# A change to a kernel

A Trainium2 kernel in Tile for eight cores. Each change is traced through the code before it is run; then its result is given, and at the end why.

## The inputs

From the reference program:

~~~python
D_MODEL = 1024
BATCH = 1
SEQ = 1024
DEPTH = 1
N_MIXERS = 3
CHUNK = 64
Q_BLOCK = 128
RMS_EPS = 1e-6
LN_EPS = 1e-5
CONV_WIDTH = D_MODEL
CONV_K = 31
FOX_HEAD_DIM = 64
FOX_HEADS = D_MODEL // FOX_HEAD_DIM
FOX_WIDTH = FOX_HEADS * FOX_HEAD_DIM
SSM_WIDTH = D_MODEL
SSM_GROUP = 16
SSM_GROUPS = SSM_WIDTH // SSM_GROUP
SSM_STATE = 64
DT_MIN = 1e-3
DT_MAX = 1e-1
N_CONV_LAYERS = len(range(0, DEPTH, N_MIXERS))
N_FOX_LAYERS = len(range(1, DEPTH, N_MIXERS))
N_SSM_LAYERS = len(range(2, DEPTH, N_MIXERS))
kernel_name = "interleaved_conv_fox_s5_trunk"
~~~

The reference program's inputs, by name, type and shape, before any split over the cores:

~~~text
x: bfloat16 [1, 1024, 1024]
norm_g: bfloat16 [1, 1024]
a_w_in: bfloat16 [1, 1024, 3072]
a_conv_w: bfloat16 [1, 31, 1024]
a_conv_b: bfloat16 [1, 1024]
a_ln_g: bfloat16 [1, 1024]
a_ln_b: bfloat16 [1, 1024]
a_w_out: bfloat16 [1, 1024, 1024]
b_w_in: bfloat16 [0, 1024, 4112]
b_f_bias: bfloat16 [0, 16]
b_q_norm: bfloat16 [0, 64]
b_k_norm: bfloat16 [0, 64]
b_w_out: bfloat16 [0, 1024, 1024]
c_w_in: bfloat16 [0, 1024, 2048]
c_log_dt: bfloat16 [0, 64]
c_a_re: bfloat16 [0, 64, 64]
c_a_im: bfloat16 [0, 64, 64]
c_b_re: bfloat16 [0, 64, 64, 16]
c_b_im: bfloat16 [0, 64, 64, 16]
c_c_re: bfloat16 [0, 64, 16, 64]
c_c_im: bfloat16 [0, 64, 16, 64]
c_d: bfloat16 [0, 1024]
c_w_glu: bfloat16 [0, 1024, 1024]
c_b_glu: bfloat16 [0, 1024]
c_w_out: bfloat16 [0, 1024, 1024]
~~~

## The kernel

This version passes the check below.

~~~python
from contextlib import ExitStack
import numpy as np
import ml_dtypes
import concourse.bass as bass
from concourse import mybir
from concourse.libnrt import PhysicalAddress, logical_to_physical_core_id, get_dma_mask_from_physical
BF = mybir.dt.bfloat16
F32 = mybir.dt.float32
ACTF = mybir.ActivationFunctionType
ALU = mybir.AluOpType
ET = mybir.EngineType
GROUP = [list(range(8))]
AXES = ("core_a", "core_b", "hbm")
D = 1024
KT = 8
TAPS = 31
PIECES = ((0,), (1,), (2, 3), (4, 5), (6, 7))
ND = 5
NT = 4 * TAPS
RMS_EPS = 1e-6
LN_EPS = 1e-5
def input_shard_spec():
    return {
        "a_conv_w": (None, None, AXES),
        "a_conv_b": (None, AXES),
    }
def const_table():
    ident = np.eye(128, dtype=np.float32)
    sel = np.zeros((128, 2, 8 * ND), np.float32)
    for g in range(4):
        for tap in range(TAPS):
            for half in range(2):
                j = 30 - tap + g + 4 * half
                if j < 8 * ND:
                    sel[g * TAPS + tap, half, j] = 0.5
    chan = np.zeros((128, 16), np.float32)
    chan[np.arange(128), np.arange(128) % 16] = 1.0
    grp = np.zeros((128, 4), np.float32)
    for g in range(4):
        grp[g * TAPS:(g + 1) * TAPS, g] = 1.0
    return np.concatenate([ident, sel.reshape(128, -1), chan, grp], axis=1).astype(ml_dtypes.bfloat16)
def peers(arm):
    node = arm.node_id_4
    me = arm.logical % 8
    base = arm.logical - me
    src = logical_to_physical_core_id(arm.logical, node)
    res = []
    for r in range(8):
        d = logical_to_physical_core_id(base + r, node)
        res.append((PhysicalAddress.from_phys(d, node_id=node), get_dma_mask_from_physical(src, d)))
    return me, res
def near_far(res):
    near = [r for r in range(1, 8) if res[r][1] == 0xffff]
    return near, [r for r in range(1, 8) if r not in near]
def runs(ranks):
    spans = []
    for r in ranks:
        if spans and spans[-1][1] == r:
            spans[-1][1] = r + 1
        else:
            spans.append([r, r + 1])
    return spans
def kernel(tc, ins, outs):
    nc = tc.nc
    out = outs[0][0].rearrange("(s h) k -> s h k", h=8)
    x = ins["x"][0]
    w_in = ins["a_w_in"][0].rearrange("(kt k) n -> k kt n", k=128)
    w_out = ins["a_w_out"][0].rearrange("(b p h) n -> h p b n", b=4, h=2)
    PSUM = bass.MemoryType.PSUM
    ctab = nc.inline_tensor(const_table(), name="ctab")
    V, S, P, T = nc.vector, nc.scalar, nc.gpsimd, nc.tensor
    sync = nc.sync
    with ExitStack() as stack:
        p = stack.enter_context(tc.tile_pool(name="s", bufs=1))
        pm = stack.enter_context(tc.tile_pool(name="pm", bufs=6, space=PSUM))
        pgate = stack.enter_context(tc.tile_pool(name="pgate", bufs=2, space=PSUM))
        stack.enter_context(tc.manual_schedule(engines={ET.PE, ET.Activation, ET.DVE, ET.SP, ET.Pool}))
        def bank(name, shape, dt=F32):
            return pm.tile(shape, dt, tag="m", name=name)
        def sb(name, shape, dt=BF):
            return p.tile(shape, dt, name=name)
        pid = P.partition_id()
        xo = sb("xo", [128, D])
        wab = sb("wab", [128, KT, 2, 128])
        wg = sb("wg", [128, KT, D])
        wo = sb("wo", [128, 8, D])
        xres = sb("xres", [128, D])
        ct = sb("ct", [128, 128 + 16 * ND + 16 + 4])
        par = sb("par", [8, 128])
        cw = sb("cw", [128, 128])
        rows = sb("rows", [1, 2, D])
        lnb = sb("lnb", [1, D])
        lng = sb("lng", [128, D])
        lngp = sb("lngp", [128, 2, 8, 64])
        for arm in tc.SwitchCoreId([ET.SP], n=128):
            me = arm.logical % 8
            sync.dma_start(out=xo[:, 0:512], in_=x[me * 128:me * 128 + 128, 0:512])
            sync.dma_start(out=xo[:, 512:1024], in_=x[me * 128:me * 128 + 128, 512:1024])
            sync.dma_start(out=ct[:], in_=ctab[:, :])
            sync.dma_start(out=par[:], in_=ins["norm_g"][0].rearrange("(r c) -> r c", r=8))
            sync.dma_start(out=wab[:, :, 0, :], in_=w_in[:, :, me * 128:me * 128 + 128])
            sync.dma_start(out=wab[:, :, 1, :], in_=w_in[:, :, D + me * 128:D + me * 128 + 128])
        for g in range(4):
            P.dma_start(out=cw[g * TAPS:(g + 1) * TAPS, :], in_=ins["a_conv_w"][0])
        sync.dma_start(out=rows[0:1, 0, 0:128], in_=ins["a_conv_b"][0:1, :])
        sync.dma_start(out=lnb[:], in_=ins["a_ln_b"][0:1, :])
        S.preload_act_table_set("silu_and_others")
        ident = ct[:, 0:128]
        sel = ct[:, 128:128 + 16 * ND].rearrange("p (h j) -> p h j", h=2)
        chan = ct[:, 128 + 16 * ND:144 + 16 * ND]
        hn = [sb(f"hn{i}", [128, 8, 16, len(q), 8]) for i, q in enumerate(PIECES)]
        recv = [sb(f"recv{h}", [128, 8, 64]) for h in range(2)]
        G = sb("G", [128, 8, D])
        cc = stack.enter_context(tc.collective(replica_groups=GROUP, shared_outs=[t[:] for t in hn + recv + [G]], sems=15))
        ones = sb("ones", [1, 128])
        V.memset(ones[:], 1.0)
        mhalf = sb("mhalf", [128, 1], F32)
        V.memset(mhalf[:], -0.5)
        uT = [sb(f"uT{h}", [128, 4, 132]) for h in range(2)]
        for h in range(2):
            V.memset(uT[h][:, :, 0:4], 0.0)
        grp = sb("grp", [128, 4], F32)
        ss = sb("ss", [128, 2], F32)
        sq = sb("sq", [128, D])
        S.activation(out=sq[:, 0:512], in_=xo[:, 0:512], func=ACTF.Square, scale=D ** -0.5, accum_out=ss[:, 0:1])
        V.scalar_tensor_tensor(out=sq[:, 512:], in0=xo[:, 512:], scalar=1.0 / D, in1=xo[:, 512:], op0=ALU.mult, op1=ALU.mult,
                               accum_out=ss[:, 1:2])
        V.tensor_copy(grp[:], ct[:, 144 + 16 * ND:])
        rs = sb("rs", [128, 1], F32)
        V.tensor_scalar(out=rs[:], in0=ss[:, 0:1], scalar1=ss[:, 1:2], scalar2=RMS_EPS, op0=ALU.add, op1=ALU.add)
        rr = sb("rr", [128, 1], F32)
        P.tensor_tensor(out=rr[:], in0=rs[:], in1=mhalf[:], op=ALU.pow)
        warm = pgate.tile([128, 4, 128], F32, tag="g", name="warm")
        def warm_up(n):
            for _ in range(n):
                T.matmul(warm[:, 0, :], lhsT=ident, rhs=ident, start=True, stop=True)
        parT = pgate.tile([128, 8], BF, tag="g", name="parT")
        warm_up(8)
        T.transpose(parT[:], par[:], ident[0:8, 0:8])
        prm = sb("prm", [128, 8], F32)
        V.tensor_copy(prm[:], parT[:])
        dg = sb("dg", [128, 128])
        V.tensor_scalar(out=dg[:], in0=ident, scalar1=rr[:], scalar2=None, op0=ALU.mult)
        bd = sb("bd", [128, KT, 4, 16])
        def block_diag(g):
            V.tensor_scalar(out=bd[0:NT, :, g, :], in0=cw[0:NT, :].rearrange("p (c m) -> p m c", m=8),
                            scalar1=grp[0:NT, g:g + 1], scalar2=None, op0=ALU.mult)
        for g in range(3):
            block_diag(g)
        warm_up(4)
        hno = [sb(f"hno{i}", [128, 16, len(q), 8]) for i, q in enumerate(PIECES)]
        xT = [bank(f"xT{i}", [128, len(q), 128]) for i, q in enumerate(PIECES)]
        for i, q in enumerate(PIECES):
            for t, kt in enumerate(q):
                T.matmul(xT[i][:, t, :], lhsT=xo[:, kt * 128:(kt + 1) * 128], rhs=dg[:], start=True, stop=True)
        for i, q in enumerate(PIECES):
            for t, kt in enumerate(q):
                src = xT[i][:, t, :].rearrange("k (s h) -> k s h", h=8)
                g = prm[:, kt:kt + 1]
                if i % 2 == 0:
                    S.activation(out=hno[i][:, :, t, :], in_=src, func=ACTF.Copy, scale=g)
                else:
                    V.tensor_scalar(out=hno[i][:, :, t, :], in0=src, scalar1=g, scalar2=None, op0=ALU.mult)
        for i in range(len(PIECES)):
            inc = cc.remote_dma_broadcast_einops(
                hn[i][:].rearrange("k r s t h -> k r (s t h)"), hno[i][:].rearrange("k s t h -> k (s t h)"),
                remote_sem=cc.sems[i], repeat="R P F -> S P R F")
            cc.wait_inc(cc.sems[i], inc, acquire=[hn[i][:]])
        block_diag(3)
        for t in (wg[:, 0, 0:1], wo[:, 0, 0:1], wo[:, 4, 0:1], xres[:, 0:1], lng[:, 0:1]):
            V.tensor_copy(t, hno[3][:, 0, 1, 0:1])
        warm_up(14)
        tps = pgate.tile([128, KT, 8 * ND], F32, tag="g", name="tps")
        for b in range(KT):
            for half in range(2):
                T.matmul(tps[64 * half:64 * half + 64, b, :], lhsT=bd[0:NT, b].rearrange("p g c -> p (g c)"),
                         rhs=sel[0:NT, half, :], start=True, stop=True)
        toep = sb("toep", [128, KT * ND, 8])
        V.tensor_copy(toep[:].rearrange("p a b -> p (a b)"), tps[:].rearrange("p a b -> p (a b)"))
        for i in range(8):
            sync.dma_start(out=wg[:, i, :], in_=w_in[:, i, 2 * D:3 * D])
        for arm in tc.SwitchCoreId([ET.SP], n=128):
            me = arm.logical % 8
            sync.dma_start(out=xres[:], in_=x.rearrange("(s h) k -> h s k", h=8)[me])
        sync.dma_start(out=lng[:], in_=ins["a_ln_g"][0:1, :].broadcast_to([128, D]))
        def load_wo(n):
            for h in range(2):
                sync.dma_start(out=wo[:, 4 * h:4 * h + 4, n * 256:(n + 1) * 256], in_=w_out[h, :, :, n * 256:(n + 1) * 256])
        load_wo(0)
        th = [sb(f"th{h}", [128, 8, 64]) for h in range(2)]
        u = [sb(f"u{h}", [128, 8, 64]) for h in range(2)]
        send = [sb(f"send{h}", [128, 8, 64]) for h in range(2)]
        sgT = [sb(f"sgT{h}", [128, 4, 128]) for h in range(2)]
        gx = sb("gx", [128, KT, 128])
        st = sb("st", [128, 2, 6], F32)
        mv = sb("mv", [128, 2], F32)
        y = [sb(f"y{n}", [128, 256]) for n in range(4)]
        z = [[bank(f"z{h}{j}", [128, 4, 128]) for j in range(2)] for h in range(2)]
        def send_cols(dst, src, sem):
            inc = cc.remote_dma_broadcast_einops(dst[:], src[:], remote_sem=cc.sems[sem], rearrange="R P S F -> S P R F")
            cc.wait_inc(cc.sems[sem], inc, acquire=[dst[:]])
        def in_proj(h, i, phs=range(8)):
            for ph in phs:
                for t, kt in enumerate(PIECES[i]):
                    T.matmul(z[h][ph // 4][:, ph % 4], lhsT=hn[i][:, :, :, t, ph].rearrange("k r s -> k (r s)"),
                             rhs=wab[:, kt].rearrange("k a (c h) -> k h a c", h=2)[:, h],
                             start=(kt == 0 and ph % 4 == 0), stop=(kt == 7), skip_group_check=True)
        zg = [pgate.tile([128, 4, 128], F32, tag="g", name=f"zg{j}") for j in range(2)]
        def gate(h):
            for kt in range(KT):
                for b in range(4):
                    T.matmul(zg[h][:, b, :], lhsT=wg[:, kt, :].rearrange("k (b p h) -> k b h p", b=4, h=2)[:, b, h], rhs=gx[:, kt, :],
                             start=(kt == 0 and b == 0), stop=(kt == KT - 1), skip_group_check=True)
        def u_half(h):
            for j in range(2):
                ph = slice(4 * j, 4 * j + 4)
                S.activation(out=th[h][:, ph], in_=z[h][j][:, :, 64:], func=ACTF.Tanh, scale=0.5)
                V.scalar_tensor_tensor(out=u[h][:, ph], in0=th[h][:, ph], scalar=1.0, in1=z[h][j][:, :, 0:64], op0=ALU.add, op1=ALU.mult)
        def u_transpose(h):
            pt = [bank(f"pt{h}{j}", [128, 2, 128], BF) for j in range(2)]
            for b in range(4):
                T.transpose(pt[b // 2][:, b % 2, :], u[h][:].rearrange("p h (c b) -> p (h c) b", b=4)[:, :, b], ident)
            S.copy(uT[h][:, 0:2, 4:], pt[0][:])
            V.tensor_copy(uT[h][:, 2:4, 4:], pt[1][:])
        cv = [None, None]
        def conv(h, bs):
            if bs[0] == 0:
                conv_start(h)
            for b in bs:
                for d in range(ND):
                    T.matmul(cv[h][b // 2][:, b % 2].rearrange("p c h -> p (c h)"), lhsT=uT[h][:, b, 4 - d:132 - d],
                             rhs=W[:, (2 * b + h) * ND + d].rearrange("p c h -> p (c h)"),
                             start=False, stop=(d == ND - 1), skip_group_check=True)
        def conv_start(h):
            cv[h] = [bank(f"cv{h}{j}", [128, 2, 16, 8]) for j in range(2)]
            for b2 in range(2):
                T.matmul(cv[h][b2][:].rearrange("p b c h -> p (b c h)"), lhsT=ones[:],
                         rhs=cbr[0:1, h, 2 * b2:2 * b2 + 2].rearrange("o b c h -> o (b c h)"),
                         start=True, stop=False, skip_group_check=True)
        def conv_out(h):
            dst = send[h][:].rearrange("p h (c b) -> p h c b", b=4)
            for j in range(2):
                o, i = dst[:, :, :, 2 * j:2 * j + 2], cv[h][j][:].rearrange("p b c h -> p h c b")
                if j == 0:
                    V.tensor_copy(o, i)
                else:
                    S.copy(o, i)
            send_cols(recv[h], send[h], 5 + h)
        for h in range(2):
            in_proj(h, 0)
        W = sb("W", [128, KT * ND, 16, 8])
        def gather_phase(i):
            q = PIECES[i]
            P.tensor_copy(gx[:, q[0]:q[-1] + 1, :], hn[i][:, :, :, :, bass.ds(pid, 1)].rearrange("k r s t o -> k t (r s o)"))
        for i in range(3):
            gather_phase(i)
        for i in range(2):
            (V if i == 0 else P).tensor_tensor(
                out=W[:, 20 * i:20 * i + 20], in0=toep[:, 20 * i:20 * i + 20, None, :].broadcast_to([128, 20, 16, 8]),
                in1=chan[:, None, :, None].broadcast_to([128, 20, 16, 8]), op=ALU.mult)
        cbr = sb("cbr", [1, 2, 4, 16, 8])
        for h in range(2):
            V.tensor_copy(cbr[0:1, h], rows[0:1, 0, 0:128].rearrange("o (c b h) -> o h b c", b=4, h=2)[:, h, :, :, None].broadcast_to([1, 4, 16, 8]))
        P.tensor_copy(rows[0:1, 1, :].rearrange("o (h r c) -> o h r c", h=2, r=8),
                      lnb[:].rearrange("o (r c h) -> o h r c", r=8, h=2))
        gather_phase(3)
        gather_phase(4)
        for i in range(1, 3):
            for h in range(2):
                in_proj(h, i)
        in_proj(0, 3)
        in_proj(0, 4)
        u_half(0)
        in_proj(1, 3)
        in_proj(1, 4, range(4))
        u_transpose(0)
        in_proj(1, 4, range(4, 8))
        u_half(1)
        conv(0, range(2))
        u_transpose(1)
        conv(0, range(2, 4))
        conv_out(0)
        conv(1, range(4))
        conv_out(1)
        for n in range(1, 4):
            for t in (wo[:, 0, n * 256:n * 256 + 1], wo[:, 4, n * 256:n * 256 + 1]):
                P.tensor_copy(t, send[1][:, 0, 0:1])
            load_wo(n)
        for h in range(2):
            gate(h)
            S.activation(out=sgT[h][:], in_=zg[h][:], func=ACTF.Silu)
        V.tensor_copy(lngp[:], lng[:].rearrange("p (r c h) -> p h r c", r=8, h=2))
        for h in range(2):
            V.bn_stats(st[:, h, :], recv[h][:].rearrange("p r c -> p (r c)"))
        V.bn_aggr(mv[:], st[:].rearrange("p a b -> p (a b)"))
        ve = sb("ve", [128, 1], F32)
        V.tensor_scalar(out=ve[:], in0=mv[:, 1:2], scalar1=LN_EPS, scalar2=None, op0=ALU.add)
        lr = sb("lr", [128, 1], F32)
        P.tensor_tensor(out=lr[:], in0=ve[:], in1=mhalf[:], op=ALU.pow)
        nt = [bank(f"nt{h}", [128, 4, 128]) for h in range(2)]
        for h in range(2):
            for b in range(4):
                T.matmul(nt[h][:, b, :], lhsT=rows[0:1, 1, (4 * h + b) * 128:(4 * h + b + 1) * 128], rhs=ones[:],
                         start=(b == 0), stop=False, skip_group_check=True)
        xg = [sb(f"xg{h}", [128, 8, 64]) for h in range(2)]
        dl = sb("dl", [128, 128])
        sv = [sb(f"sv{h}", [128, 4, 128]) for h in range(2)]
        vT = [sb(f"vT{h}", [128, 4, 128]) for h in range(2)]
        warm2 = bank("warm2", [128, 4, 128])
        def warm_late(n):
            for _ in range(n):
                T.matmul(warm2[:, 0, :], lhsT=ident, rhs=ident, start=True, stop=True)
        warm_late(10)
        for h in range(2):
            V.scalar_tensor_tensor(out=xg[h][:], in0=recv[h][:], scalar=mv[:, 0:1], in1=lngp[:, h], op0=ALU.subtract, op1=ALU.mult)
            if h == 0:
                V.tensor_scalar(out=dl[:], in0=ident, scalar1=lr[:], scalar2=None, op0=ALU.mult)
            for b in range(4):
                T.matmul(nt[h][:, b, :], lhsT=xg[h][:, 2 * b:2 * b + 2, :].rearrange("p r c -> p (r c)"), rhs=dl[:],
                         start=False, stop=True, skip_group_check=True)
            warm_late(6)
            S.activation(out=sv[h][:], in_=nt[h][:], func=ACTF.Silu)
        for h in range(2):
            V.tensor_tensor(out=vT[h][:], in0=sv[h][:], in1=sgT[h][:], op=ALU.mult)
        yp = [bank(f"yp{n}", [128, 256]) for n in range(4)]
        def out_proj(ms, n):
            for m in ms:
                T.matmul(yp[n][:], lhsT=vT[m // 4][:, m % 4, :], rhs=wo[:, m, n * 256:(n + 1) * 256], start=(m == 0), stop=(m == 7))
        lo, hi = range(4), range(4, 8)
        for ms, n in ((lo, 0), (lo, 1), (hi, 0), (hi, 1), (lo, 2), (hi, 2), (lo, 3), (hi, 3)):
            out_proj(ms, n)
        for n in range(4):
            V.tensor_tensor(out=y[n][:], in0=yp[n][:], in1=xres[:, n * 256:(n + 1) * 256], op=ALU.add)
        for arm in tc.SwitchCoreId([ET.Pool], n=128):
            me, res = peers(arm)
            dst, mask = res[0]
            near, far = near_far(res)
            for n in range(4):
                if me != 0:
                    cc.remote_dma(G[:, me, n * 256:(n + 1) * 256], y[n][:], remote_sem=cc.sems[(7 if mask == 0xffff else 11) + n],
                                  pid=dst.pnc, routing_id=dst.rid, dma_engine_mask=mask)
                else:
                    for grp_, sem in ((near, 7), (far, 11)):
                        cc.wait_inc(cc.sems[sem + n], sum(bin(res[r][1]).count("1") for r in grp_),
                                    acquire=[G[:, r, n * 256:(n + 1) * 256] for r in grp_])
        for arm in tc.SwitchCoreId([ET.SP, ET.Activation], n=128):
            me, res = peers(arm)
            if me == 0:
                near, far = near_far(res)
                for n in range(4):
                    S.dma_start(out=out[:, 0, n * 256:(n + 1) * 256], in_=y[n][:])
                for kind, n in ((1, 0), (2, 0), (1, 1), (2, 1), (1, 2), (2, 2), (1, 3), (2, 3)):
                    cols = slice(n * 256, (n + 1) * 256)
                    for a, b in runs(near if kind == 1 else far):
                        sync.dma_start(out=out[:, a:b, cols], in_=G[:, a:b, cols])
~~~

## The check

Each version is built for the chip and then run in the instruction-level simulator with its race detector on. The run must end, and the outputs must be finite and agree with the reference within bounds. A version can fail by a data race, a semaphore race, a deadlock, NaN or inf, wrong values, a read of memory that it has not written, or a refusal by the build. The simulator fills memory that was never written with NaN and refuses most reads of bytes that still belong to an earlier tile. Tile gives a tile its slot at its first write; tiles of one tag take their slots in the order in which the code first writes them, while other ready work may be reordered; a deadlock over slots is found when the kernel is built.

## Change 1, to the kernel above

~~~diff
--- before.py
+++ after.py
@@ -98,10 +98,9 @@
             sync.dma_start(out=xo[:, 512:1024], in_=x[me * 128:me * 128 + 128, 512:1024])
             sync.dma_start(out=ct[:], in_=ctab[:, :])
             sync.dma_start(out=par[:], in_=ins["norm_g"][0].rearrange("(r c) -> r c", r=8))
+            sync.dma_start(out=cw[0:NT, :].rearrange("(g t) c -> g t c", g=4), in_=ins["a_conv_w"][0:1].broadcast_to([4, TAPS, 128]))
             sync.dma_start(out=wab[:, :, 0, :], in_=w_in[:, :, me * 128:me * 128 + 128])
             sync.dma_start(out=wab[:, :, 1, :], in_=w_in[:, :, D + me * 128:D + me * 128 + 128])
-        for g in range(4):
-            P.dma_start(out=cw[g * TAPS:(g + 1) * TAPS, :], in_=ins["a_conv_w"][0])
         sync.dma_start(out=rows[0:1, 0, 0:128], in_=ins["a_conv_b"][0:1, :])
         sync.dma_start(out=lnb[:], in_=ins["a_ln_b"][0:1, :])
         S.preload_act_table_set("silu_and_others")
@@ -137,15 +136,17 @@
         parT = pgate.tile([128, 8], BF, tag="g", name="parT")
         warm_up(8)
         T.transpose(parT[:], par[:], ident[0:8, 0:8])
+        bd = sb("bd", [128, KT, 4, 16])
+        def block_diag(g):
+            V.tensor_scalar(out=bd[0:NT, :, g, :], in0=cw[0:NT, :].rearrange("p (c m) -> p m c", m=8),
+                            scalar1=grp[0:NT, g:g + 1], scalar2=None, op0=ALU.mult)
+        for g in range(2):
+            block_diag(g)
         prm = sb("prm", [128, 8], F32)
         V.tensor_copy(prm[:], parT[:])
         dg = sb("dg", [128, 128])
         V.tensor_scalar(out=dg[:], in0=ident, scalar1=rr[:], scalar2=None, op0=ALU.mult)
-        bd = sb("bd", [128, KT, 4, 16])
-        def block_diag(g):
-            V.tensor_scalar(out=bd[0:NT, :, g, :], in0=cw[0:NT, :].rearrange("p (c m) -> p m c", m=8),
-                            scalar1=grp[0:NT, g:g + 1], scalar2=None, op0=ALU.mult)
-        for g in range(3):
+        for g in range(2, 4):
             block_diag(g)
         warm_up(4)
         hno = [sb(f"hno{i}", [128, 16, len(q), 8]) for i, q in enumerate(PIECES)]
@@ -166,10 +167,8 @@
                 hn[i][:].rearrange("k r s t h -> k r (s t h)"), hno[i][:].rearrange("k s t h -> k (s t h)"),
                 remote_sem=cc.sems[i], repeat="R P F -> S P R F")
             cc.wait_inc(cc.sems[i], inc, acquire=[hn[i][:]])
-        block_diag(3)
         for t in (wg[:, 0, 0:1], wo[:, 0, 0:1], wo[:, 4, 0:1], xres[:, 0:1], lng[:, 0:1]):
             V.tensor_copy(t, hno[3][:, 0, 1, 0:1])
-        warm_up(14)
         tps = pgate.tile([128, KT, 8 * ND], F32, tag="g", name="tps")
         for b in range(KT):
             for half in range(2):
@@ -248,6 +247,7 @@
             send_cols(recv[h], send[h], 5 + h)
         for h in range(2):
             in_proj(h, 0)
+        warm_up(14)
         W = sb("W", [128, KT * ND, 16, 8])
         def gather_phase(i):
             q = PIECES[i]
@@ -286,6 +286,11 @@
             for t in (wo[:, 0, n * 256:n * 256 + 1], wo[:, 4, n * 256:n * 256 + 1]):
                 P.tensor_copy(t, send[1][:, 0, 0:1])
             load_wo(n)
+        nt = [bank(f"nt{h}", [128, 4, 128]) for h in range(2)]
+        for h in range(2):
+            for b in range(4):
+                T.matmul(nt[h][:, b, :], lhsT=rows[0:1, 1, (4 * h + b) * 128:(4 * h + b + 1) * 128], rhs=ones[:],
+                         start=(b == 0), stop=False, skip_group_check=True)
         for h in range(2):
             gate(h)
             S.activation(out=sgT[h][:], in_=zg[h][:], func=ACTF.Silu)
@@ -297,11 +302,6 @@
         V.tensor_scalar(out=ve[:], in0=mv[:, 1:2], scalar1=LN_EPS, scalar2=None, op0=ALU.add)
         lr = sb("lr", [128, 1], F32)
         P.tensor_tensor(out=lr[:], in0=ve[:], in1=mhalf[:], op=ALU.pow)
-        nt = [bank(f"nt{h}", [128, 4, 128]) for h in range(2)]
-        for h in range(2):
-            for b in range(4):
-                T.matmul(nt[h][:, b, :], lhsT=rows[0:1, 1, (4 * h + b) * 128:(4 * h + b + 1) * 128], rhs=ones[:],
-                         start=(b == 0), stop=False, skip_group_check=True)
         xg = [sb(f"xg{h}", [128, 8, 64]) for h in range(2)]
         dl = sb("dl", [128, 128])
         sv = [sb(f"sv{h}", [128, 4, 128]) for h in range(2)]
@@ -310,7 +310,6 @@
         def warm_late(n):
             for _ in range(n):
                 T.matmul(warm2[:, 0, :], lhsT=ident, rhs=ident, start=True, stop=True)
-        warm_late(10)
         for h in range(2):
             V.scalar_tensor_tensor(out=xg[h][:], in0=recv[h][:], scalar=mv[:, 0:1], in1=lngp[:, h], op0=ALU.subtract, op1=ALU.mult)
             if h == 0:
~~~

### Trace

1. The hunks in order.
 - The `cw` load becomes one SP DMA inside the `SwitchCoreId` arm. Its destination is `cw[0:NT, :].rearrange("(g t) c -> g t c", g=4)` and its source is a broadcast `[4, 31, 128]`. Four Pool DMAs go.
 - `bd` and `block_diag` move before `prm`; groups 0, 1 run there and 2, 3 run after `dg`.
 - `block_diag(3)` after the broadcasts and `warm_up(14)` before `tps` go.
 - `warm_up(14)` reappears after `in_proj(h, 0)`, which concerns tag "g" with two slots.
 - `nt` and its eight bias matmuls move before `gate`, which concerns tag "m" with six slots.
 - `warm_late(10)` goes.

2. Tag "g". First writes run `warm`, `parT`, `tps`, `zg0`, `zg1`. `warm` now lives past the first write of `tps`. Must `tps` have the slot of `warm`? That would deadlock, since `warm_up(14)` follows `tps` on PE. Slots come from a free pool, however, and the last reader of `parT` is `V.tensor_copy(prm[:], parT[:])`, before `tps`. So `tps` takes the slot of `parT`. Later `toep` frees that slot for `zg0`, and the last warm-up matmul frees the other for `zg1`. No cycle remains.

3. Tag "m". First writes: five `xT`, four `z`, two `pt0`, two `cv0`, two `pt1`, two `cv1`, two `nt`, `warm2`, four `yp`. The order is unchanged, since `gate` writes no "m" tile. At `nt`, the slots of `z`, `pt` and `cv0` free through `u_half`, the `uT` copies and `conv_out`. None of those waits for a later PE instruction. `warm2` now starts in `warm_late(6)` at h = 0, still after `nt` and with `start=True`.

4. Does `nt` still accumulate correctly? `start=(b == 0)` clears the bank bits once, and b = 1..3 write other columns, so they overwrite. The later `xg` matmuls with `start=False` add. `gate` between them writes pgate banks only. The operand `rows[0:1, 1, ...]` comes from `P.tensor_copy(rows[0:1, 1, :]...` ahead of `gather_phase(3)`; `ones` is set early. Closed by those writers.

5. `block_diag` reads `cw` and `grp`. `grp` is written by `V.tensor_copy(grp[:], ct[:, 144 + 16 * ND:])` earlier on the same engine, with Tile's tracking. All four groups precede the `tps` matmuls. `bd` is a single buffer and has no earlier use. The removed `block_diag(3)` carried no wait needed elsewhere, and the marker copies from `hno[3]` stay.

6. The new DMA. `cw` is `[128, 128]` bf16, so a row is 256 bytes. Dim 0 of the destination has step 31 rows, count 4; dim 1 has step 1 row, count 31; dim 2 has 128 contiguous elements. The source has `[0, 4]`, `[128, 31]`, `[1, 128]`, and its shape matches. The source may repeat, as a broadcast.

7. Is a partition step in dim 1 of the SBUF side legal? The Trainium skill's DMA page (DMA: Bandwidth & Descriptors) says that an SBUF-side pattern whose non-leading dim steps whole partitions builds and runs but mis-addresses: the partition comes from dim 0 only, and later steps run along that partition's row. Trips by that rule:
 - g = 0, t = 0 lands in partition 0 of `cw`.
 - g = 0, t = 1 lands in partition 0, 256 bytes on, beyond the row of `cw`.
 - g = 0, t = 30 lands 7680 bytes on.
 - g = 3, t = 0 lands in partition 93.
 
 Only partitions 0, 31, 62, 93 of `cw` are then filled, and other tiles' bytes are overwritten.

8. Could the two outer dims fold? 31 rows times 31 equals the outer step, so the destination alone steps evenly over 124 rows. The source steps 0 in g and 128 in t, so the pair cannot merge together. No printed line folds it, and the lowering is not shown.

9. Who then reads? `block_diag(0)` reads `cw[0:NT, :]`, 124 partitions, of which 120 have no writer now that the Pool DMAs `cw[g * TAPS:(g + 1) * TAPS, :]` are gone. Those bytes hold NaN fill.

10. Weighing: the slot, accumulation and ordering changes close. The `cw` load is the riskiest access, and by the stated rule it mis-addresses on every schedule. The forecast is a read of never-written `cw` rows in `block_diag(0)`. The doubt is whether the simulator instead walks the pattern flat, in which case the version would pass.

Verdict before the run: it reads memory that it has not written, or goes out of bounds (chance of passing: 45 in 100).

### Result

The version read memory that it had not written, or went out of bounds.

~~~text
concourse.bass_interp.WorkerFailure: Worker process crashed during simulation: 1 (exit code 1), 2 (exit code 1), 3 (exit code 1), 4 (exit code 1), 5 (exit code 1), 6 (exit code 1), 7 (exit code 1), 8 (exit code 1)
Worker 1 raised ValueError: cw_114: access pattern [[3968, 4], [1, 3968]] at element offset 0, with 2-byte elements, spans bytes [0, 7936) of each partition, counted from the tensor's first byte there, but the tensor's bytes there are [0, 256). On trn2 a run past the end does not wrap into the next partition: it lands on whatever is allocated after the tensor in the same one. Keep the access inside the tensor, or allocate one tensor that covers the whole range
(The other workers' errors are in this exception's `raised`, and on stderr.)
~~~

## Trying a fix

Step 7 found it: `cw_114` with `[[3968, 4], [1, 3968]]` is its dim 0 of 31 rows and its 31 rows run along one partition, to byte 7936 against 256. A repair must step partitions in dim 0 alone: four SP loads, one per group.

~~~diff
--- before.py
+++ after.py
@@ -99,5 +99,6 @@
             sync.dma_start(out=ct[:], in_=ctab[:, :])
             sync.dma_start(out=par[:], in_=ins["norm_g"][0].rearrange("(r c) -> r c", r=8))
-            sync.dma_start(out=cw[0:NT, :].rearrange("(g t) c -> g t c", g=4), in_=ins["a_conv_w"][0:1].broadcast_to([4, TAPS, 128]))
+            for g in range(4):
+                sync.dma_start(out=cw[g * TAPS:(g + 1) * TAPS, :], in_=ins["a_conv_w"][0])
             sync.dma_start(out=wab[:, :, 0, :], in_=w_in[:, :, me * 128:me * 128 + 128])
             sync.dma_start(out=wab[:, :, 1, :], in_=w_in[:, :, D + me * 128:D + me * 128 + 128])
~~~

Each destination now has 31 partitions in dim 0 and 128 elements within a row, and the four groups write all 124 rows that `block_diag` reads. The loads stay on SP inside the arm, each with its own completion to wait for. The new cost is three more DMAs per arm. The moved `nt` and `warm_up(14)` could still hide a fault, but the build had accepted their slots before the simulator ran, so a pass is likely. Chance of passing: 91 in 100.

The patched version passed the check.

The pass confirms that the patch cures the fault: each of the four loads steps partitions in dim 0 only and stays inside its row, though the patched version was not run on a chip. It keeps the loads on SP in the arm and gives up the merge into one DMA. They could also stand after the arm, beside the load of `rows`, since their source does not use `me`. The other hunks passed only together.

## Why change 1 failed

The rule that decides it stands in the Trainium skill's DMA page: the partition of an SBUF-side DMA pattern comes from dim 0 alone, and a later step of whole rows runs on inside that partition. Before the change, each Pool load's destination `cw[g * TAPS:(g + 1) * TAPS, :]` stepped partitions in dim 0 and kept to its row.

On a chip the bytes would land in unrelated SBUF, as that page reports from trn2. This kernel on a chip was not run.

The trace in hindsight. Step 7 decided it: with g = 0, t = 1 the write is already 256 bytes on, past the row. Its numbers recount: 30 x 256 = 7680, and the starts are 0, 31, 62 and 93.

Step 10 is false on how the failure is met: "a read of never-written `cw` rows in `block_diag(0)`". The refusal is of the DMA's own span. Step 9's 124 - 4 = 120 unwritten partitions is right, but that read is not what the message reports.

The result settles the doubts of steps 8 and 10: no fold into 124 rows rescued the pattern, and the simulator does not walk it flat. Step 8's "31 rows times 31 equals the outer step" is false: dim 1 steps one row, 31 times, and those 31 rows equal the outer step.

The slot and accumulation arguments of steps 2 to 4 hold in the patched version, which was built and ran to the end with right values.

To carry over. When several DMAs into partition blocks of an SBUF tile are merged into one, check that only dim 0 of the SBUF side steps partitions, and compare the later dims' span in bytes with the tile's bytes per partition.
